# A change to a kernel

A Trainium2 kernel in Tile for eight cores. Each change is traced through the code before it is run; then its result is given, and at the end why.

## The inputs

From the reference program:

~~~python
D_MODEL = 1024
BATCH = 1
SEQ = 256
DEPTH = 1
DEC_BATCH = 1
DEC_SEQ = 1024
PAST_LEN = 128
GLA_HEADS = 4
GLA_DK = 64
GLA_DV = 128
GLA_QK_WIDTH = GLA_HEADS * GLA_DK
GLA_WIDTH = GLA_HEADS * GLA_DV
GLA_GATE_RANK = 16
GLA_GATE_TAU = 16.0
GLA_CHUNK = 64
RWKV_HEAD = 64
RWKV_WIDTH = D_MODEL - GLA_WIDTH
RWKV_HEADS = RWKV_WIDTH // RWKV_HEAD
RWKV_DECAY_RANK = 64
RWKV_AAA_RANK = 64
RWKV_GATE_RANK = 128
RWKV_GN_EPS = 64e-5
MIX_WIDTH = GLA_WIDTH + RWKV_WIDTH
GLA_SPLITS = (GLA_QK_WIDTH, GLA_QK_WIDTH, GLA_WIDTH, GLA_WIDTH, GLA_GATE_RANK, GLA_GATE_RANK)
RWKV_SPLITS = (RWKV_WIDTH, RWKV_WIDTH, RWKV_WIDTH, RWKV_DECAY_RANK, RWKV_DECAY_RANK, RWKV_AAA_RANK, RWKV_GATE_RANK)
GLA_COLS = sum(GLA_SPLITS)
RWKV_COLS = sum(RWKV_SPLITS)
IN_COLS = GLA_COLS + RWKV_COLS
D_FF = 2816
MEM_TOKENS = 256
MEM_HEADS = 4
MEM_HEAD_DIM = D_MODEL // MEM_HEADS
LN_EPS = 1e-5
DEEPNORM_ALPHA = (2.0 * DEPTH) ** 0.25
DEEPNORM_BETA = (8.0 * DEPTH) ** -0.25
~~~

## The kernel

This version passes the check below. Parts that the changes do not touch are left out, as marked.

~~~python
import math
import numpy as np
import ml_dtypes
from concourse import mybir
import concourse.bass as bass
ACT = mybir.ActivationFunctionType
ALU = mybir.AluOpType
BF = mybir.dt.bfloat16
F32 = mybir.dt.float32
HF = mybir.dt.float16
U16 = mybir.dt.uint16
P = 128
GROUPS = [list(range(8))]
ALPHA = 2.0 ** 0.25
NT = 164
NFF = 22
DECAY_SCALE = -math.exp(-0.5)
DUMP = None
def dump(name, ap):
    if DUMP is not None:
        DUMP(name, ap)
def input_shard_spec():
    return {}
def _consts():
    cols, parts, off = {}, [], 0
    def add(name, a):
        nonlocal off
        full = np.zeros((P, a.shape[1]), np.float32)
        full[: a.shape[0]] = a
        cols[name] = (off, a.shape[1])
        parts.append(full)
        off += a.shape[1]
# ... lines 33 to 56 left out
    for l in range(7):
        m = 1 << l
        lo = ((r // (2 * m) == c // (2 * m)) & ((r // m) % 2 == 1) & ((c // m) % 2 == 0)).astype(np.float32)
        add(f"lv{l}_0", lo)
        add(f"lv{l}_1", lo.T)
    return cols, np.concatenate(parts, 1).astype(ml_dtypes.bfloat16)
def kernel(tc, ins, outs):
    nc = tc.nc
    V, S, T, G = nc.vector, nc.scalar, nc.tensor, nc.gpsimd
    ccols, cdata = _consts()
    cdram = nc.inline_tensor(cdata, name="consts_tab")
    pm = np.ones((8, P, 2), np.float32)
    pm[0, :, 0] = 0
    pm[7, :, 1] = 0
    mdram = nc.inline_tensor(pm, name="edge_tab")
    pid = nc.sync.partition_id()
    from contextlib import ExitStack
    es = ExitStack()
    with es:
        pool = es.enter_context(tc.sbuf_pool(name="main", bufs=1))
        wpool = es.enter_context(tc.sbuf_pool(name="wts", bufs=1))
        psp = es.enter_context(tc.psum_pool(name="ps", bufs=1))
        def ps(shape, dt=F32, tag="ps", bufs=6):
            return psp.tile(shape, dt, name="ps_" + tag, tag=tag, bufs=bufs)
        def sb(shape, dt, name, tag=None, bufs=1):
            return pool.tile(shape, dt, name=name, tag=tag or name, bufs=bufs)
        def wtile(shape, name):
            return wpool.tile(shape, BF, name=name, tag="w", bufs=5)
        def mm(out, lhsT, rhs, start=True, stop=True, **kw):
            T.matmul(out, lhsT, rhs, start=start, stop=stop, **kw)
        xs = sb([P, 1024], BF, "xs", tag="sgS")
        xp = sb([36, 1024], BF, "xp", tag="sgP")
        X, XP = ins["x_sample"][0], ins["x_prompt"][0]
        nc.sync.dma_start(out=xs[:], in_=X[bass.ds(pid * 128, 128), :])
        nc.sync.dma_start(out=xp[1:33, :], in_=XP[bass.ds(pid * 32, 32), :])
        nc.sync.dma_start(out=xp[0:1, :], in_=XP[bass.ds((pid * 32 + 255) % 256, 1), :])
        nc.sync.dma_start(out=xp[33:34, :], in_=XP[bass.ds((pid * 32 + 32) % 256, 1), :])
        nc.sync.dma_start(out=xp[34:35, :], in_=X[bass.ds((pid * 128 + 1023) % 1024, 1), :])
        nc.sync.dma_start(out=xp[35:36, :], in_=X[bass.ds((pid * 128 + 128) % 1024, 1), :])
        ct = sb([P, cdata.shape[1]], BF, "consts")
        nc.scalar.dma_start(out=ct[:, 0:P], in_=cdram[:, 0:P])
        nc.scalar.dma_start(out=ct[:, P:], in_=cdram[:, P:])
        def C(name):
            o, n = ccols[name]
            return ct[:, o : o + n]
        edge = sb([P, 2], F32, "edge")
        nc.sync.dma_start(out=edge[:], in_=mdram[bass.ds(pid, 1), :, :].rearrange("o p c -> (o p) c"))
        def ffn_in_load(w, c):
            wt = wtile([P, 8, 2, 256], "win")
            for h in range(2):
                nc.sync.dma_start(
                    out=wt[:, :, h, :],
                    in_=w[:, h * 2816 + c * 256 : h * 2816 + (c + 1) * 256].rearrange("(k p) f -> p k f", p=P),
                )
            return wt
        ident = C("ident")
        identH = sb([P, P], HF, "identH")
        G.tensor_copy(identH[:], ident)
        va = sb([P, P], BF, "va")
        vb = sb([P, P], BF, "vb")
        V.memset(va[:], 0.0)
        V.memset(vb[:], 0.0)
        pcol = {}
        row = [0, 0]
        def vec(which, name, n=None):
            t = (va, vb)[which]
            ap = ins[name][tuple(slice(None) for _ in ins[name].shape)].flatten()
            n = n or ap.shape[0]
            k = n // P
            r0 = row[which]
            G.dma_start(out=t[r0 : r0 + k, :], in_=ap[0 : k * P].rearrange("(r c) -> r c", c=P))
            pcol[name] = (which, r0)
            row[which] += k
        for nme in ["ln_ffn1_g", "ln_ffn1_b", "mem_ln_g", "mem_ln_b", "ln_mix_g", "ln_mix_b", "ln_ca_g", "ln_ca_b",
                    "ln_ffn2_g", "ln_ffn2_b"]:
            vec(0, nme)
        for nme in ["rwkv_mu_prev", "rwkv_mu_next"]:
            ap = ins[nme][tuple(slice(None) for _ in ins[nme].shape)].flatten()
            r0 = row[1]
            G.dma_start(out=vb[r0 : r0 + 13, :], in_=ap[0:1664].rearrange("(r c) -> r c", c=P))
            G.dma_start(out=vb[r0 + 13 : r0 + 14, 0:64], in_=ap[1664:1728].rearrange("(r c) -> r c", c=64))
            G.dma_start(out=vb[r0 + 14 : r0 + 15, :], in_=ap[1728:1856].rearrange("(r c) -> r c", c=P))
            pcol[nme] = (1, r0)
            row[1] += 15
        for nme in ["rwkv_k_k", "rwkv_k_a", "rwkv_a0", "rwkv_r_k", "rwkv_lnx_g", "rwkv_lnx_b", "gla_norm_g"]:
            vec(1, nme)
        pva = sb([P, P], F32, "pva")
        pvb = sb([P, P], F32, "pvb")
        for t, o in ((va, pva), (vb, pvb)):
            pt = ps([P, P], BF)
            T.transpose(pt[:], t[:], ident)
            V.tensor_copy(o[:], pt[:])
        def pv(name, k=0, n=1, rows=slice(0, P)):
            which, r0 = pcol[name]
            return (pva, pvb)[which][rows, r0 + k : r0 + k + n]
        xT = sb([P, 8, NT], BF, "xT", tag="mixT")
        pt = ps([P, 8, P], BF)
        for k in range(8):
            T.transpose(pt[:, k, :], xs[:, k * P : (k + 1) * P], ident)
        V.tensor_copy(xT[:, :, 1:129], pt[:])
        pt = ps([P, 8, 36], BF)
        for k in range(8):
            T.transpose(pt[:, k, :], xp[:, k * P : (k + 1) * P], ident[0:36, 0:36])
        V.tensor_copy(xT[:, :, 130:164], pt[:, :, 0:34])
        V.tensor_copy(xT[:, :, 0:1], pt[:, :, 34:35])
        V.tensor_copy(xT[:, :, 129:130], pt[:, :, 35:36])
        def ffn(w_in, w_out, xin, n, zout):
            hT = sb([P, NFF, NT], HF, "hT")
            for c in range(11):
                wt = ffn_in_load(w_in, c)
                pg = ps([P, 2, n])
                pu = ps([P, 2, n])
                for which, pp in ((0, pg), (1, pu)):
                    for j in range(2):
                        for k in range(8):
                            mm(pp[:, j, :], wt[:, k, which, j * P : (j + 1) * P], xin(k), k == 0, k == 7)
                sg = sb([P, 2, n], HF, "sg", bufs=2)
                S.activation(sg[:], pg[:], ACT.Silu)
                V.tensor_tensor(hT[:, 2 * c : 2 * c + 2, 0:n], sg[:], pu[:], ALU.mult)
            for c in range(4):
                po = ps([P, 2, n])
                for j2 in range(2):
                    wt = wtile([P, NFF, P], "wout")
                    o = c * 256 + j2 * P
                    nc.sync.dma_start(out=wt[:], in_=w_out[:, o : o + P].rearrange("(j p) f -> p j f", p=P))
                    for j in range(NFF):
                        mm(po[:, j2, :], wt[:, j, :], hT[:, j, 0:n], j == 0, j == NFF - 1)
                zout(c, po)
        def layer_norm(z, n, g, b, out, eps):
            sq = sb([P, 8, NT], BF, "lnsq")
            for c in range(4):
                V.tensor_tensor(sq[:, 2 * c : 2 * c + 2, 0:n], z[:, 2 * c : 2 * c + 2, 0:n], z[:, 2 * c : 2 * c + 2, 0:n], ALU.mult)
            s1 = ps([P, n], tag="st", bufs=2)
            s2 = ps([P, n], tag="st", bufs=2)
            for k in range(8):
                mm(s1[:], C("ones1k"), z[:, k, 0:n], k == 0, k == 7)
            for k in range(8):
                mm(s2[:], C("ones1k"), sq[:, k, 0:n], k == 0, k == 7)
            mean = sb([P, NT], HF, "lnmean")
            msq = sb([P, NT], F32, "lnmsq")
            var = sb([P, NT], F32, "lnvar")
            rstd = sb([P, NT], HF, "lnrstd")
            V.tensor_copy(mean[:, 0:n], s1[:])
            S.activation(msq[:, 0:n], s1[:], ACT.Square)
            V.scalar_tensor_tensor(var[:, 0:n], s2[:], float(eps), msq[:, 0:n], ALU.add, ALU.subtract)
            V.tensor_scalar(var[:, 0:n], var[:, 0:n], float(eps), None, ALU.max)
            S.activation(var[:, 0:n], var[:, 0:n], ACT.Ln)
            S.activation(rstd[:, 0:n], var[:, 0:n], ACT.Exp, scale=-0.5)
            tt = sb([P, 8, NT], HF, "lnt", tag="lnsq")
            for c in range(4):
                sl = slice(2 * c, 2 * c + 2)
                V.tensor_tensor(tt[:, sl, 0:n], z[:, sl, 0:n], mean[:, 0:n].unsqueeze(1).broadcast_to([P, 2, n]), ALU.subtract)
                V.tensor_tensor(tt[:, sl, 0:n], tt[:, sl, 0:n], rstd[:, 0:n].unsqueeze(1).broadcast_to([P, 2, n]), ALU.mult)
                for k in range(2 * c, 2 * c + 2):
                    V.tensor_scalar(out(k), tt[:, k, 0:n], pv(g, k), pv(b, k), ALU.mult, ALU.add)
        z1 = sb([P, 8, NT], HF, "z")
        def z_ffn1(c, po):
            V.scalar_tensor_tensor(z1[:, 2 * c : 2 * c + 2, :], po[:], 0.5 / ALPHA, xT[:, 2 * c : 2 * c + 2, :], ALU.mult, ALU.add)
        ffn(ins["ffn1_w_in"][0], ins["ffn1_w_out"][0], lambda k: xT[:, k, :], NT, z_ffn1)
        x1T = sb([P, 8, NT], HF, "x1T")
        layer_norm(z1, NT, "ln_ffn1_g", "ln_ffn1_b", lambda k: x1T[:, k, :], 1e-5 / ALPHA ** 2)
        for col, e in ((0, 0), (130, 0), (129, 1), (163, 1)):
            V.tensor_scalar(x1T[:, :, col], x1T[:, :, col], edge[:, e : e + 1], None, ALU.mult)
        dump("x1T", x1T[:])
        mT = sb([P, 8, 512], HF, "mT", tag="hT")
        for s4 in range(4):
            src = (ins["mem_prompt"], ins["mem_sample"])[s4 // 2][0]
            mt = sb([P, 1024], BF, "memt", bufs=2)
            nc.sync.dma_start(out=mt[:], in_=src[(s4 % 2) * P : (s4 % 2 + 1) * P, :])
            st = sb([P, 2, 6], F32, "memst", bufs=2)
            for hh in range(2):
                V.bn_stats(st[:, hh, :], mt[:, hh * 512 : (hh + 1) * 512])
            ag = sb([P, 2], F32, "memag", bufs=2)
            V.bn_aggr(ag[:], st[:])
            V.tensor_scalar(ag[:, 1:2], ag[:, 1:2], 1e-5, None, ALU.add)
            S.activation(ag[:, 1:2], ag[:, 1:2], ACT.Ln)
            S.activation(ag[:, 1:2], ag[:, 1:2], ACT.Exp, scale=-0.5)
            mn = sb([P, 1024], HF, "memn", tag="la_ab", bufs=2)
            V.tensor_scalar(mn[:], mt[:], ag[:, 0:1], ag[:, 1:2], ALU.subtract, ALU.mult)
            pt = ps([P, 8, P], HF)
            for k in range(8):
                T.transpose(pt[:, k, :], mn[:, k * P : (k + 1) * P], identH)
            for k in range(8):
                V.tensor_scalar(mT[:, k, s4 * P : (s4 + 1) * P], pt[:, k, :], pv("mem_ln_g", k), pv("mem_ln_b", k), ALU.mult, ALU.add)
        wkv = sb([P, 8, 256], BF, "wkv", tag="bkbd")
        for hh in range(2):
            nc.sync.dma_start(
                out=wkv[:, :, hh * P : (hh + 1) * P],
                in_=ins["ca_w_kv"][0][:, bass.ds(hh * 1024 + pid * P, P)].rearrange("(k p) f -> p k f", p=P),
            )
        kvmine = sb([P, 1024], HF, "kvmine", tag="Ps")
        pk = ps([P, 512])
        for k in range(8):
            mm(pk[:], wkv[:, k, 0:P], mT[:, k, :], k == 0, k == 7)
        S.copy(kvmine[:, 0:512], pk[:])
        pk = ps([P, 4, P])
        for t4 in range(4):
            for k in range(8):
                mm(pk[:, t4, :], mT[:, k, t4 * P : (t4 + 1) * P], wkv[:, k, P : 2 * P], k == 0, k == 7)
        S.copy(kvmine[:, 512:1024], pk[:].rearrange("p a b -> p (a b)"))
        def broadcast(dst, src, sems_name, **kw):
            with tc.collective(replica_groups=GROUPS, shared_outs=[dst], sems=1) as cc:
                (recv,) = cc.sems
                inc = cc.remote_dma_broadcast_einops(dst, src, remote_sem=recv, **kw)
                cc.wait_inc(recv, inc, acquire=[dst])
        mw = ins["mix_w_in"][0]
        def wload(src, c0, n):
            wt = wtile([P, 8, 512], "wmix")
            nc.sync.dma_start(out=wt[:, :, 0:n], in_=src[:, c0 : c0 + n].rearrange("(k p) f -> p k f", p=P))
            return wt
        wup = sb([P, 2, 512], BF, "wup")
        G.memset(wup[:], 0.0)
        G.dma_start(out=wup[0:64, 0, :], in_=ins["rwkv_w_up_fwd"][0])
        G.dma_start(out=wup[64:128, 1, :], in_=ins["rwkv_w_up_bwd"][0])
        w0 = sb([P, 2, 512], BF, "w0")
        G.memset(w0[:], 0.0)
        G.dma_start(out=w0[0:1, 0, :], in_=ins["rwkv_w0_fwd"][:, :])
        G.dma_start(out=w0[0:1, 1, :], in_=ins["rwkv_w0_bwd"][:, :])
        gup = sb([32, 2, 256], BF, "gup")
        G.memset(gup[:], 0.0)
        G.dma_start(out=gup[0:16, 0, :], in_=ins["gla_gate_up_fwd"][0])
        G.dma_start(out=gup[16:32, 1, :], in_=ins["gla_gate_up_bwd"][0])
        gb0 = sb([32, 2, 256], BF, "gb0")
        G.memset(gb0[:], 0.0)
        G.dma_start(out=gb0[0:1, 0, :], in_=ins["gla_gate_b_fwd"][:, :])
        G.dma_start(out=gb0[0:1, 1, :], in_=ins["gla_gate_b_bwd"][:, :])
        aup = sb([64, 512], BF, "aup")
        G.dma_start(out=aup[:], in_=ins["rwkv_a_up"][0])
        gateup = sb([P, 512], BF, "gateup")
        G.dma_start(out=gateup[:], in_=ins["rwkv_g_up"][0])
# ... lines 287 to 289 left out
        V.tensor_scalar(cmu[:], cmu[:], -1.0, 1.0, ALU.mult, ALU.add)
        def proj(wt, c0, m):
            pp = ps([m, NT])
            for k in range(8):
                mm(pp[:], wt[:, k, c0 : c0 + m], x1T[:, k, :], k == 0, k == 7)
            return pp
        def shift(pp, m, idx, out):
            psb = sb([P, NT], HF, "sh_p", bufs=3)
            t0 = sb([P, NT], F32, "sh_0", bufs=3)
            S.copy(psb[0:m, :], pp[:])
            S.mul(t0[0:m, :], pp[:], cmu[0:m, idx : idx + 1])
            V.scalar_tensor_tensor(t0[0:m, 1:163], psb[0:m, 0:162], pvb[0:m, mp0 + idx : mp0 + idx + 1], t0[0:m, 1:163], ALU.mult, ALU.add)
            mnx = pvb[0:m, mn0 + idx : mn0 + idx + 1]
            V.scalar_tensor_tensor(out[:, 0:128], psb[0:m, 2:130], mnx, t0[0:m, 1:129], ALU.mult, ALU.add)
            V.scalar_tensor_tensor(out[:, 128:160], psb[0:m, 132:164], mnx, t0[0:m, 131:163], ALU.mult, ALU.add)
        wt = wtile([P, 8, 512], "wmix")
# ... lines 306 to 314 left out
        pp = proj(wt, 0, 32)
# ... lines 316 to 331 left out
        aT = sb([P, 4, 160], HF, "aT")
# ... lines 333 to 337 left out
        for i in range(4):
            pp = ps([P, 160])
            mm(pp[:], gateup[:, i * P : (i + 1) * P], gdT[:])
            V.tensor_copy(gateT[:, i, :], pp[:])
        def rw_block(c0, idx0, name):
            o = sb([P, 4, 160], HF, name)
            wt = wload(mw, 1568 + c0, 512)
            for i in range(4):
                shift(proj(wt, i * P, P), P, idx0 + i, o[:, i, :])
            return o
# ... lines 348 to 351 left out
        wt = wload(mw, 0, 512)
        for i in range(4):
            pp = proj(wt, i * P, P)
            S.mul(qkT[:, i, 0:128], pp[:, 1:129], 0.125 if i < 2 else 1.0)
            S.mul(qkT[:, i, 128:160], pp[:, 131:163], 0.125 if i < 2 else 1.0)
        vgT = sb([P, 4, 160], HF, "vgT")
        wt = wload(mw, 512, 512)
        for i in range(4):
            pp = proj(wt, i * P, P)
            S.copy(vgT[:, i, 0:128], pp[:, 1:129])
            S.copy(vgT[:, i, 128:160], pp[:, 131:163])
        ggn = sb([P, 4, 160], HF, "ggn")
        wt = wload(mw, 1024, 512)
        for i in range(4):
            pp = proj(wt, i * P, P)
            sgm = sb([P, NT], HF, "sgm", bufs=2)
            S.activation(sgm[:], pp[:], ACT.Sigmoid)
            V.scalar_tensor_tensor(ggn[:, i, 0:128], pp[:, 1:129], pv("gla_norm_g", i), sgm[:, 1:129], ALU.mult, ALU.mult)
            V.scalar_tensor_tensor(ggn[:, i, 128:160], pp[:, 131:163], pv("gla_norm_g", i), sgm[:, 131:163], ALU.mult, ALU.mult)
        kkT = sb([P, 4, 160], HF, "kkT")
        kq = sb([P, 4, 160], BF, "kq")
        for i in range(4):
            V.tensor_scalar(kkT[:, i, :], krT[:, i, :], pv("rwkv_k_k", i), None, ALU.mult)
        V.tensor_tensor(kq[:], kkT[:], kkT[:], ALU.mult)
        rn = sb([P, 4, 160], F32, "rn")
        for i in range(0, 4, 2):
            pp = ps([P, 2, 160])
            mm(pp[:], C("blk64"), kq[:, i : i + 2, :])
            V.tensor_scalar(rn[:, i : i + 2, :], pp[:], 1e-24, None, ALU.max)
        rnb = sb([P, 4, 160], F32, "rnb")
        S.activation(rn[:], rn[:], ACT.Ln, scale=2.0 ** 30)
        lnb = sb([P, 1], F32, "lnb")
        V.memset(lnb[:], 15.0 * math.log(2.0))
        S.activation(rnb[:], rn[:], ACT.Exp, scale=-0.5, bias=lnb[:])
        V.tensor_tensor(kkT[:], kkT[:], rnb[:], ALU.mult)
        k2T = sb([P, 4, 160], HF, "k2T")
        for i in range(4):
# ... lines 389 to 408 left out
        for d in range(2):
            for i in range(4):
# ... lines 411 to 416 left out
                E = sb([P, 322], BF, "E", bufs=2)
                E2 = sb([P, 160], BF, "E2", bufs=2)
                S.activation(E[:], pp[:], ACT.Exp, scale=DECAY_SCALE)
                S.activation(E2[:], pp[:, 0:160], ACT.Exp, scale=-DECAY_SCALE)
                V.tensor_tensor(ar[:, d, i, 1, :], rT[:, i, :], E[:, 0:160], ALU.mult)
                V.tensor_tensor(ar[:, d, i, 0, :], kkT[:, i, :], E[:, 160:320], ALU.mult)
                V.tensor_tensor(bt[:, d, i, :], nbT[:, i, :], E2[:], ALU.mult)
                V.tensor_tensor(kt[:, d, i, :], k2T[:, i, :], E2[:], ALU.mult)
                V.tensor_copy(rho[:, d, i, :], E[:, 320:322])
        sc = sb([P, 20, 4, P], HF, "sc")
        Tm = sb([P, 20, P], HF, "Tm")
        TT = sb([P, 20, P], HF, "TT")
        G.tensor_copy(Tm[:], ident.unsqueeze(1).broadcast_to([P, 20, P]))
        G.tensor_copy(TT[:], ident.unsqueeze(1).broadcast_to([P, 20, P]))
        def lvmask(l, d, n):
            return C(f"lv{l}_{d}").bitcast(U16).unsqueeze(1).broadcast_to([P, n, P])
        def evac_scores(u, d, pp):
            V.tensor_tensor(sc[:, u, :, :].rearrange("p a b -> p (a b)"), pp[:], C(f"smask{d}"), ALU.mult)
            V.copy_predicated(TT[:, u, :], C(f"lv0_{1 - d}").bitcast(U16), pp[:, 0:P])
        for d in range(2):
            for h in range(8):
                i, hp = h // 2, h % 2
                hs = slice(hp * 64, hp * 64 + 64)
                pp = ps([P, 512])
                pv4 = pp[:].rearrange("p (x y c) -> p x y c", x=2, y=2)
# ... lines 442 to 454 left out
        Bt = sb([P, 20, P], BF, "Bt")
        bk = sb([P, 2, 16, 64], BF, "bk")
        vtok = sb([P, 8, 64], HF, "vtok")
        vpu = sb([P, 2, 64], HF, "vpu")
        bkbd = sb([P, 2, 4, 4, 64], BF, "bkbd")
# ... lines 460 to 470 left out
        pt = ps([P, 4, P], HF)
# ... lines 472 to 474 left out
        pt = ps([P, 6, P], BF)
# ... lines 476 to 484 left out
        for d in range(2):
            V.tensor_copy(Bt[:, 16 + 2 * d : 18 + 2 * d, 0:64], pt[:, d * 3, :].rearrange("p (a b) -> p a b", a=2))
            for i in range(4):
                qs = slice(i * 32, i * 32 + 32)
                V.tensor_copy(bkbd[qs, :, 2 * d : 2 * d + 2, i, :], pt[qs, d * 3 + 1 : d * 3 + 3, :].rearrange("p q (a b) -> p q a b", a=2))
        def vunit(u):
            return vtok[:, u % 8, :] if u < 16 else vpu[:, u % 2, :]
        for g0 in range(0, 20, 8):
            n = min(8, 20 - g0)
            pp = ps([P, 8, 64])
            for u in range(g0, g0 + n):
                mm(pp[:, u - g0, :], sc[:, u, 1, :], vunit(u))
            S.copy(Bt[:, g0 : g0 + n, 64:128], pp[:, 0:n, :])
        Xb = sb([P, 20, P], HF, "Xb")
        groups = [(0, 4, 0), (8, 4, 1), (4, 4, 0), (12, 4, 1), (16, 2, 0), (18, 2, 1)]
        for l in range(7):
            for u0, n, d in groups:
                if u0 >= 16 and l >= 5:
                    continue
                px = ps([P, n, P])
                for u in range(u0, u0 + n):
                    mm(px[:, u - u0, :], sc[:, u, 0, :], Tm[:, u, :])
                if l == 0:
                    V.copy_predicated(Tm[:, u0 : u0 + n, :], lvmask(0, d, n), px[:])
                    continue
                S.copy(Xb[:, u0 : u0 + n, :], px[:])
                if l < 6 and not (u0 >= 16 and l == 4):
                    pa = ps([P, n, P])
                    for u in range(u0, u0 + n):
                        mm(pa[:, u - u0, :], TT[:, u, :], Xb[:, u, :])
                    V.copy_predicated(Tm[:, u0 : u0 + n, :], lvmask(l, d, n), pa[:])
                pb = ps([P, n, P])
                for u in range(u0, u0 + n):
                    mm(pb[:, u - u0, :], Xb[:, u, :], TT[:, u, :])
                V.copy_predicated(TT[:, u0 : u0 + n, :], lvmask(l, 1 - d, n), pb[:])
        WU = sb([P, 20, P], BF, "WU")
        for u0, n, d in groups:
            pp = ps([P, n, P])
            for u in range(u0, u0 + n):
                mm(pp[:, u - u0, :], TT[:, u, :], Bt[:, u, :])
            S.copy(WU[:, u0 : u0 + n, :], pp[:])
        laS = sb([P, 2, 256], HF, "laS")
        laP = sb([P, 2, 256], HF, "laP")
        G.memset(laP[:], 0.0)
        for src_, n, out_ in ((ggT[:, 0:128], 128, laS), (ggT[:, 128:160], 32, laP)):
            pp = ps([n, 2, 256])
            for d in range(2):
                mm(pp[:, d, :], src_, gup[:, d, :], True, False)
                mm(pp[:, d, :], C("row0")[0:32, 0:n], gb0[:, d, :], False, True)
            ab = sb([P, 2, 256], F32, "la_ab", bufs=2)
            S.activation(ab[0:n], pp[:], ACT.Abs)
            S.activation(ab[0:n], ab[0:n], ACT.Exp, scale=-1.0)
# ... lines 537 to 541 left out
        for d in range(2):
            for i in range(2):
# ... lines 544 to 548 left out
                E = sb([P, 162], BF, "Eg", bufs=2)
# ... lines 550 to 559 left out
        for hp in range(2):
# ... lines 561 to 573 left out
            for d in range(2):
                V.copy_predicated(gap_[:, hp, d, :], C(f"gpm{d}")[0:64, :].bitcast(U16), pp[:, d, :])
        kgt = sb([P, 2, 4, 64], BF, "kgt")
        vgt = sb([P, 4, P], HF, "vgt")
        pt = ps([P, 4, P], BF)
        pth = ps([P, 4, P], HF)
        for d in range(2):
            for i in range(2):
                T.transpose(pt[:, d * 2 + i, :], ktg[:, d, i, 0:128], ident)
        for i in range(4):
            T.transpose(pth[:, i, :], vgT[:, i, 0:128], identH)
        S.copy(kgt[:].rearrange("p a b c -> p (a b c)"), pt[:, 0:4, :].rearrange("p a b -> p (a b)"))
        S.copy(vgt[:], pth[:])
        kgb = sb([64, 2, 2, 2, 64], BF, "kgb")
        vgp = sb([64, 2, P], HF, "vgp")
        G.memset(kgb[:], 0.0)
        pt = ps([64, 2, P], BF)
        pth = ps([64, 2, P], HF)
        for i in range(2):
            qs = slice(i * 32, i * 32 + 32)
            for d in range(2):
                T.transpose(pt[qs, d, :], ktg[:, d, i, 128:160], ident)
            for hp in range(2):
                T.transpose(pth[qs, hp, :], vgT[:, 2 * i + hp, 128:160], identH)
        for i in range(2):
            qs = slice(i * 32, i * 32 + 32)
            V.tensor_copy(kgb[qs, :, :, i, :], pt[qs, 0:2, :].rearrange("p d (a b) -> p d a b", a=2))
        V.tensor_copy(vgp[:], pth[:])
        FS = 388
        send1 = sb([P, 8, FS], BF, "send1", tag="Tm")
        recv1 = sb([P, 8, FS], BF, "recv1", tag="TT")
        G.memset(send1[:, :, 387:388], 0.0)
        rid = sb([P, 8, 64], BF, "rid")
        for hp in range(2):
            G.tensor_copy(rid[hp * 64 : hp * 64 + 64, :, :], ident[hp * 64 : hp * 64 + 64, hp * 64 : hp * 64 + 64].unsqueeze(1).broadcast_to([64, 8, 64]))
        for sq_ in range(2):
            pm_ = ps([P, 8, 64])
            mm(pm_[:].rearrange("p a b -> p (a b)"), ident, rid[:].rearrange("p a b -> p (a b)"), True, True)
            pg_ = ps([P, 8, 64])
            for d in range(2):
                ds_ = slice(d * 64, d * 64 + 64)
                for h in range(8):
                    i, hp = h // 2, h % 2
                    u = d * 8 + h if sq_ == 0 else 16 + d * 2 + hp
                    btk = bk[:, 0, u, :] if sq_ == 0 else bkbd[:, 0, d * 2 + hp, i, :]
                    ktk = bk[:, 1, u, :] if sq_ == 0 else bkbd[:, 1, d * 2 + hp, i, :]
                    mm(pm_[ds_, h, :], WU[:, u, 0:64], btk, False, True, skip_group_check=True)
                    mm(pg_[ds_, h, :], btk, WU[:, u, 64:128], True, False)
                    mm(pg_[ds_, h, :], ktk, vunit(u), False, True)
# ... lines 623 to 648 left out
        QT = sb([P, 8, 160], BF, "QT", tag="Bt")
# ... lines 650 to 659 left out
        pp = ps([P, 2, 4, 32])
# ... lines 661 to 708 left out
        py = ps([P, 4, P])
# ... lines 710 to 731 left out
        po = ps([P, 4, P])
        pop = ps([P, 4, 32])
        for h in range(4):
            i, hp = h // 2, h % 2
            for d in range(2):
                mm(po[:, h, :], vgt[:, h, :], ga[:, hp, d, i, :], d == 0, False)
            mm(po[:, h, :], recv2[:, h * 2, 128:256], qsh[:, h, 0:128], False, True)
        for hp in range(2):
            for d in range(2):
                mm(pop[:].rearrange("p (i q) t -> p q i t", q=2)[:, hp], vgp[:, hp, :], gap_[:, hp, d, :].rearrange("p (a b) -> p a b", a=2), hp == 0 and d == 0, True, skip_group_check=True)
        for h in range(4):
            mm(pop[:, h, :], recv2[:, h * 2 + 1, 128:256], qsh[:, h, 128:160], False, True, skip_group_check=True)
        oT = sb([P, 4, 160], HF, "oT", tag="kkT")
        oq = sb([P, 4, 160], BF, "oq", tag="kq")
        S.copy(oT[:, :, 0:128], po[:])
        S.copy(oT[:, :, 128:160], pop[:])
        V.tensor_tensor(oq[:], oT[:], oT[:], ALU.mult)
        kvall = sb([P, 8, 1024], HF, "kvall", tag="sc")
        broadcast(kvall[:], kvmine[:], "kv", repeat="R p f -> S p R f")
        mixT = sb([P, 8, 160], HF, "mixT")
        lr = sb([P, 4, 160], F32, "lr", tag="rn")
        lrb = sb([P, 4, 160], HF, "lrb", tag="nbT")
        eps_t = sb([P, 2], F32, "eps_t")
        V.memset(eps_t[:, 0:1], 1e-5)
        V.memset(eps_t[:, 1:2], 64e-5)
# ... lines 757 to 784 left out
        dump("mixT", mixT[:])
        def square_proj(w, src, evac):
            for c in range(2):
                wt = wload(w, c * 512, 512)
                for j2 in range(2):
                    pp = ps([P, 2, 160])
                    for j in range(2):
                        for k in range(8):
                            mm(pp[:, j, :], wt[:, k, (j2 * 2 + j) * P : (j2 * 2 + j + 1) * P], src[:, k, :], k == 0, k == 7)
                    evac(c * 4 + j2 * 2, pp)
        z2 = sb([P, 8, NT], HF, "z")
        def z_mix(k0, pp):
            V.scalar_tensor_tensor(z2[:, k0 : k0 + 2, 0:128], pp[:, :, 0:128], 1.0 / ALPHA, x1T[:, k0 : k0 + 2, 1:129], ALU.mult, ALU.add)
            V.scalar_tensor_tensor(z2[:, k0 : k0 + 2, 128:160], pp[:, :, 128:160], 1.0 / ALPHA, x1T[:, k0 : k0 + 2, 131:163], ALU.mult, ALU.add)
# ... lines 799 to 804 left out
        Ps = sb([P, 4, 256], HF, "Ps")
# ... lines 806 to 830 left out
        PT = sb([P, 4, 2, 160], HF, "PT", tag="ar")
# ... lines 832 to 836 left out
        pt = ps([P, 2, P], HF)
# ... lines 838 to 851 left out
        z3 = sb([P, 8, NT], HF, "z")
        def z_ca(k0, pp):
            V.scalar_tensor_tensor(z3[:, k0 : k0 + 2, 0:160], pp[:], 1.0 / ALPHA, x2T[:, k0 : k0 + 2, :], ALU.mult, ALU.add)
        square_proj(ins["ca_w_o"][0], oaT, z_ca)
# ... lines 856 to 858 left out
        z4 = sb([P, 8, NT], HF, "z")
        def z_ffn2(c, po):
            V.scalar_tensor_tensor(z4[:, 2 * c : 2 * c + 2, 0:160], po[:], 0.5 / ALPHA, x3T[:, 2 * c : 2 * c + 2, :], ALU.mult, ALU.add)
        ffn(ins["ffn2_w_in"][0], ins["ffn2_w_out"][0], lambda k: x3T[:, k, :], 160, z_ffn2)
# ... lines 863 to 866 left out
        pt = ps([P, 8, P], HF)
        for k in range(8):
            T.transpose(pt[:, k, :], x4T[:, k, 0:128], identH)
        S.copy(ys[:], pt[:].rearrange("p a b -> p (a b)"))
        pt = ps([32, 8, P], HF)
        for k in range(8):
            T.transpose(pt[:, k, :], x4T[:, k, 128:160], identH)
        V.tensor_copy(yp[:], pt[:].rearrange("p a b -> p (a b)"))
        ysa = sb([P, 8, 1024], BF, "ysa", tag="sc")
        yph = [wpool.tile([32, 8, 512], BF, name=f"ypa{i}", tag="w", bufs=5) for i in range(2)]
        with tc.collective(replica_groups=GROUPS, shared_outs=[ysa[:], yph[0][:], yph[1][:]], sems=3) as cc:
            i1 = cc.remote_dma_broadcast_einops(ysa[:], ys[:], remote_sem=cc.sems[0], repeat="R p f -> S p R f")
            i2 = [cc.remote_dma_broadcast_einops(yph[i][:], yp[:, i * 512 : i * 512 + 512], remote_sem=cc.sems[1 + i], repeat="R p f -> S p R f") for i in range(2)]
            cc.wait_inc(cc.sems[0], i1, acquire=[ysa[:]])
            for i in range(2):
                cc.wait_inc(cc.sems[1 + i], i2[i], acquire=[yph[i][:]])
        nc.sync.dma_start(out=outs[1][0].rearrange("(r p) f -> p r f", p=P), in_=ysa[:])
        for i in range(2):
            nc.scalar.dma_start(out=outs[0][0][:, i * 512 : i * 512 + 512].rearrange("(r p) f -> p r f", p=32), in_=yph[i][:])
~~~

## The check

Each version is built for the chip and then run in the instruction-level simulator with its race detector on. The run must end, and the outputs must be finite and agree with the reference within bounds. A version can fail by a data race, a semaphore race, a deadlock, NaN or inf, wrong values, a read of memory that it has not written, or a refusal by the build. The simulator fills memory that was never written with NaN and refuses most reads of bytes that still belong to an earlier tile. Tile gives a tile its slot at its first write; tiles of one tag take their slots in the order in which the code first writes them, while other ready work may be reordered; a deadlock over slots is found when the kernel is built.

## Change 1, to the kernel above

~~~diff
--- before.py
+++ after.py
@@ -70,6 +70,7 @@
     pm[7, :, 1] = 0
     mdram = nc.inline_tensor(pm, name="edge_tab")
     pid = nc.sync.partition_id()
+    pida = nc.scalar.partition_id()
     from contextlib import ExitStack
     es = ExitStack()
     with es:
@@ -88,19 +89,19 @@
         xp = sb([36, 1024], BF, "xp", tag="sgP")
         X, XP = ins["x_sample"][0], ins["x_prompt"][0]
         nc.sync.dma_start(out=xs[:], in_=X[bass.ds(pid * 128, 128), :])
-        nc.sync.dma_start(out=xp[1:33, :], in_=XP[bass.ds(pid * 32, 32), :])
-        nc.sync.dma_start(out=xp[0:1, :], in_=XP[bass.ds((pid * 32 + 255) % 256, 1), :])
-        nc.sync.dma_start(out=xp[33:34, :], in_=XP[bass.ds((pid * 32 + 32) % 256, 1), :])
-        nc.sync.dma_start(out=xp[34:35, :], in_=X[bass.ds((pid * 128 + 1023) % 1024, 1), :])
-        nc.sync.dma_start(out=xp[35:36, :], in_=X[bass.ds((pid * 128 + 128) % 1024, 1), :])
         ct = sb([P, cdata.shape[1]], BF, "consts")
         nc.scalar.dma_start(out=ct[:, 0:P], in_=cdram[:, 0:P])
+        nc.scalar.dma_start(out=xp[1:33, :], in_=XP[bass.ds(pida * 32, 32), :])
+        nc.scalar.dma_start(out=xp[0:1, :], in_=XP[bass.ds((pida * 32 + 255) % 256, 1), :])
+        nc.scalar.dma_start(out=xp[33:34, :], in_=XP[bass.ds((pida * 32 + 32) % 256, 1), :])
+        nc.scalar.dma_start(out=xp[34:35, :], in_=X[bass.ds((pida * 128 + 1023) % 1024, 1), :])
+        nc.scalar.dma_start(out=xp[35:36, :], in_=X[bass.ds((pida * 128 + 128) % 1024, 1), :])
         nc.scalar.dma_start(out=ct[:, P:], in_=cdram[:, P:])
         def C(name):
             o, n = ccols[name]
             return ct[:, o : o + n]
         edge = sb([P, 2], F32, "edge")
-        nc.sync.dma_start(out=edge[:], in_=mdram[bass.ds(pid, 1), :, :].rearrange("o p c -> (o p) c"))
+        nc.scalar.dma_start(out=edge[:], in_=mdram[bass.ds(pida, 1), :, :].rearrange("o p c -> (o p) c"))
         def ffn_in_load(w, c):
             wt = wtile([P, 8, 2, 256], "win")
             for h in range(2):
@@ -142,10 +143,6 @@
             vec(1, nme)
         pva = sb([P, P], F32, "pva")
         pvb = sb([P, P], F32, "pvb")
-        for t, o in ((va, pva), (vb, pvb)):
-            pt = ps([P, P], BF)
-            T.transpose(pt[:], t[:], ident)
-            V.tensor_copy(o[:], pt[:])
         def pv(name, k=0, n=1, rows=slice(0, P)):
             which, r0 = pcol[name]
             return (pva, pvb)[which][rows, r0 + k : r0 + k + n]
@@ -160,9 +157,11 @@
         V.tensor_copy(xT[:, :, 130:164], pt[:, :, 0:34])
         V.tensor_copy(xT[:, :, 0:1], pt[:, :, 34:35])
         V.tensor_copy(xT[:, :, 129:130], pt[:, :, 35:36])
-        def ffn(w_in, w_out, xin, n, zout):
+        def ffn(w_in, w_out, xin, n, zout, hooks={}):
             hT = sb([P, NFF, NT], HF, "hT")
             for c in range(11):
+                if c in hooks:
+                    hooks[c]()
                 wt = ffn_in_load(w_in, c)
                 pg = ps([P, 2, n])
                 pu = ps([P, 2, n])
@@ -175,12 +174,14 @@
                 V.tensor_tensor(hT[:, 2 * c : 2 * c + 2, 0:n], sg[:], pu[:], ALU.mult)
             for c in range(4):
                 po = ps([P, 2, n])
+                wts = []
+                for hh in range(2):
+                    wt = wtile([P, 11, 256], "wout")
+                    nc.sync.dma_start(out=wt[:], in_=w_out[hh * 1408 : hh * 1408 + 1408, c * 256 : c * 256 + 256].rearrange("(j p) f -> p j f", p=P))
+                    wts.append(wt)
                 for j2 in range(2):
-                    wt = wtile([P, NFF, P], "wout")
-                    o = c * 256 + j2 * P
-                    nc.sync.dma_start(out=wt[:], in_=w_out[:, o : o + P].rearrange("(j p) f -> p j f", p=P))
                     for j in range(NFF):
-                        mm(po[:, j2, :], wt[:, j, :], hT[:, j, 0:n], j == 0, j == NFF - 1)
+                        mm(po[:, j2, :], wts[j // 11][:, j % 11, j2 * P : (j2 + 1) * P], hT[:, j, 0:n], j == 0, j == NFF - 1)
                 zout(c, po)
         def layer_norm(z, n, g, b, out, eps):
             sq = sb([P, 8, NT], BF, "lnsq")
@@ -209,20 +210,26 @@
                 V.tensor_tensor(tt[:, sl, 0:n], tt[:, sl, 0:n], rstd[:, 0:n].unsqueeze(1).broadcast_to([P, 2, n]), ALU.mult)
                 for k in range(2 * c, 2 * c + 2):
                     V.tensor_scalar(out(k), tt[:, k, 0:n], pv(g, k), pv(b, k), ALU.mult, ALU.add)
-        z1 = sb([P, 8, NT], HF, "z")
-        def z_ffn1(c, po):
-            V.scalar_tensor_tensor(z1[:, 2 * c : 2 * c + 2, :], po[:], 0.5 / ALPHA, xT[:, 2 * c : 2 * c + 2, :], ALU.mult, ALU.add)
-        ffn(ins["ffn1_w_in"][0], ins["ffn1_w_out"][0], lambda k: xT[:, k, :], NT, z_ffn1)
-        x1T = sb([P, 8, NT], HF, "x1T")
-        layer_norm(z1, NT, "ln_ffn1_g", "ln_ffn1_b", lambda k: x1T[:, k, :], 1e-5 / ALPHA ** 2)
-        for col, e in ((0, 0), (130, 0), (129, 1), (163, 1)):
-            V.tensor_scalar(x1T[:, :, col], x1T[:, :, col], edge[:, e : e + 1], None, ALU.mult)
-        dump("x1T", x1T[:])
-        mT = sb([P, 8, 512], HF, "mT", tag="hT")
-        for s4 in range(4):
-            src = (ins["mem_prompt"], ins["mem_sample"])[s4 // 2][0]
-            mt = sb([P, 1024], BF, "memt", bufs=2)
-            nc.sync.dma_start(out=mt[:], in_=src[(s4 % 2) * P : (s4 % 2 + 1) * P, :])
+        mT = sb([P, 8, 512], HF, "mT", tag="sc")
+        wkv = sb([P, 8, 256], BF, "wkv", tag="bkbd")
+        kvmine = sb([P, 1024], HF, "kvmine", tag="Ps")
+        memt = [sb([P, 1024], BF, f"memt{i}", tag=("Tm", "TT", "Xb", "Bt")[i]) for i in range(4)]
+        def mem_load():
+            for s4 in range(4):
+                src = (ins["mem_prompt"], ins["mem_sample"])[s4 // 2][0]
+                nc.sync.dma_start(out=memt[s4][:], in_=src[(s4 % 2) * P : (s4 % 2 + 1) * P, :])
+            for hh in range(2):
+                nc.sync.dma_start(
+                    out=wkv[:, :, hh * P : (hh + 1) * P],
+                    in_=ins["ca_w_kv"][0][:, bass.ds(hh * 1024 + pid * P, P)].rearrange("(k p) f -> p k f", p=P),
+                )
+        def params():
+            for t, o in ((va, pva), (vb, pvb)):
+                pt = ps([P, P], BF)
+                T.transpose(pt[:], t[:], ident)
+                V.tensor_copy(o[:], pt[:])
+        def mem_norm(s4):
+            mt = memt[s4]
             st = sb([P, 2, 6], F32, "memst", bufs=2)
             for hh in range(2):
                 V.bn_stats(st[:, hh, :], mt[:, hh * 512 : (hh + 1) * 512])
@@ -231,29 +238,35 @@
             V.tensor_scalar(ag[:, 1:2], ag[:, 1:2], 1e-5, None, ALU.add)
             S.activation(ag[:, 1:2], ag[:, 1:2], ACT.Ln)
             S.activation(ag[:, 1:2], ag[:, 1:2], ACT.Exp, scale=-0.5)
-            mn = sb([P, 1024], HF, "memn", tag="la_ab", bufs=2)
+            mn = sb([P, 1024], HF, "memn", tag=("WU", "bk")[s4 % 2])
             V.tensor_scalar(mn[:], mt[:], ag[:, 0:1], ag[:, 1:2], ALU.subtract, ALU.mult)
             pt = ps([P, 8, P], HF)
             for k in range(8):
-                T.transpose(pt[:, k, :], mn[:, k * P : (k + 1) * P], identH)
+                T.transpose(pt[:, k, :], mn[:, k * P : (k + 1) * P], identH[:])
             for k in range(8):
                 V.tensor_scalar(mT[:, k, s4 * P : (s4 + 1) * P], pt[:, k, :], pv("mem_ln_g", k), pv("mem_ln_b", k), ALU.mult, ALU.add)
-        wkv = sb([P, 8, 256], BF, "wkv", tag="bkbd")
-        for hh in range(2):
-            nc.sync.dma_start(
-                out=wkv[:, :, hh * P : (hh + 1) * P],
-                in_=ins["ca_w_kv"][0][:, bass.ds(hh * 1024 + pid * P, P)].rearrange("(k p) f -> p k f", p=P),
-            )
-        kvmine = sb([P, 1024], HF, "kvmine", tag="Ps")
-        pk = ps([P, 512])
-        for k in range(8):
-            mm(pk[:], wkv[:, k, 0:P], mT[:, k, :], k == 0, k == 7)
-        S.copy(kvmine[:, 0:512], pk[:])
-        pk = ps([P, 4, P])
-        for t4 in range(4):
+        def mem_kv():
+            pk = ps([P, 512])
             for k in range(8):
-                mm(pk[:, t4, :], mT[:, k, t4 * P : (t4 + 1) * P], wkv[:, k, P : 2 * P], k == 0, k == 7)
-        S.copy(kvmine[:, 512:1024], pk[:].rearrange("p a b -> p (a b)"))
+                mm(pk[:], wkv[:, k, 0:P], mT[:, k, :], k == 0, k == 7)
+            S.copy(kvmine[:, 0:512], pk[:])
+            pk = ps([P, 4, P])
+            for t4 in range(4):
+                for k in range(8):
+                    mm(pk[:, t4, :], mT[:, k, t4 * P : (t4 + 1) * P], wkv[:, k, P : 2 * P], k == 0, k == 7)
+            S.copy(kvmine[:, 512:1024], pk[:].rearrange("p a b -> p (a b)"))
+        hooks1 = {3: mem_load, 5: params, 10: mem_kv}
+        for s4 in range(4):
+            hooks1[6 + s4] = lambda s4=s4: mem_norm(s4)
+        z1 = sb([P, 8, NT], HF, "z")
+        def z_ffn1(c, po):
+            V.scalar_tensor_tensor(z1[:, 2 * c : 2 * c + 2, :], po[:], 0.5 / ALPHA, xT[:, 2 * c : 2 * c + 2, :], ALU.mult, ALU.add)
+        ffn(ins["ffn1_w_in"][0], ins["ffn1_w_out"][0], lambda k: xT[:, k, :], NT, z_ffn1, hooks1)
+        x1T = sb([P, 8, NT], HF, "x1T")
+        layer_norm(z1, NT, "ln_ffn1_g", "ln_ffn1_b", lambda k: x1T[:, k, :], 1e-5 / ALPHA ** 2)
+        for col, e in ((0, 0), (130, 0), (129, 1), (163, 1)):
+            V.tensor_scalar(x1T[:, :, col], x1T[:, :, col], edge[:, e : e + 1], None, ALU.mult)
+        dump("x1T", x1T[:])
         def broadcast(dst, src, sems_name, **kw):
             with tc.collective(replica_groups=GROUPS, shared_outs=[dst], sems=1) as cc:
                 (recv,) = cc.sems
@@ -368,6 +381,8 @@
             S.activation(sgm[:], pp[:], ACT.Sigmoid)
             V.scalar_tensor_tensor(ggn[:, i, 0:128], pp[:, 1:129], pv("gla_norm_g", i), sgm[:, 1:129], ALU.mult, ALU.mult)
             V.scalar_tensor_tensor(ggn[:, i, 128:160], pp[:, 131:163], pv("gla_norm_g", i), sgm[:, 131:163], ALU.mult, ALU.mult)
+        kvall = sb([P, 8, 1024], HF, "kvall", tag="hT")
+        broadcast(kvall[:], kvmine[:], "kv", repeat="R p f -> S p R f")
         kkT = sb([P, 4, 160], HF, "kkT")
         kq = sb([P, 4, 160], BF, "kq")
         for i in range(4):
@@ -430,9 +445,20 @@
         G.tensor_copy(TT[:], ident.unsqueeze(1).broadcast_to([P, 20, P]))
         def lvmask(l, d, n):
             return C(f"lv{l}_{d}").bitcast(U16).unsqueeze(1).broadcast_to([P, n, P])
+        def half(ap, l, par):
+            return ap.rearrange("p u (b q m) -> p u b q m", q=2, m=1 << l)[:, :, :, par, :]
+        def lvh(l, d, par, n):
+            v = C(f"lv{l}_{d}").bitcast(U16).rearrange("p (b q m) -> p b q m", q=2, m=1 << l)[:, :, par, :]
+            return v.unsqueeze(1).broadcast_to([P, n, 64 >> l, 1 << l])
         def evac_scores(u, d, pp):
-            V.tensor_tensor(sc[:, u, :, :].rearrange("p a b -> p (a b)"), pp[:], C(f"smask{d}"), ALU.mult)
-            V.copy_predicated(TT[:, u, :], C(f"lv0_{1 - d}").bitcast(U16), pp[:, 0:P])
+            dst = sc[:, u, :, :].rearrange("p a b -> p (a b)")
+            V.copy_predicated(half(TT[:, u : u + 1, :], 0, 1 - d), lvh(0, 1 - d, 1 - d, 1), half(pp[:, 0:P].unsqueeze(1), 0, 1 - d))
+            if u % 2 == 0:
+                V.tensor_tensor(dst, pp[:], C(f"smask{d}"), ALU.mult)
+            else:
+                raw = sb([P, 512], HF, "scr", tag="la_ab", bufs=2)
+                S.copy(raw[:], pp[:])
+                G.tensor_tensor(dst, raw[:], C(f"smask{d}"), ALU.mult)
         for d in range(2):
             for h in range(8):
                 i, hp = h // 2, h % 2
@@ -496,27 +522,41 @@
                 mm(pp[:, u - g0, :], sc[:, u, 1, :], vunit(u))
             S.copy(Bt[:, g0 : g0 + n, 64:128], pp[:, 0:n, :])
         Xb = sb([P, 20, P], HF, "Xb")
+        G.memset(Xb[:], 0.0)
+        tgroups = [[(0, 8, 0)], [(8, 8, 1)], [(16, 2, 0), (18, 2, 1)]]
+        for l in range(7):
+            for parts in tgroups:
+                if parts[0][0] >= 16 and l >= 5:
+                    continue
+                last = l == 6 or (parts[0][0] >= 16 and l == 4)
+                nn = sum(p_[1] for p_ in parts)
+                u00 = parts[0][0]
+                def tview(t):
+                    return t[:].rearrange("p u (b m) -> p u b m", m=1 << l)
+                px = ps([P, nn, 64])
+                for u0, n, d in parts:
+                    for u in range(u0, u0 + n):
+                        mm(px[:, u - u00, :], sc[:, u, 0, :], half(Tm[:, u : u + 1, :], l, d)[:, 0])
+                if l == 0:
+                    for u0, n, d in parts:
+                        V.copy_predicated(half(Tm[:, u0 : u0 + n, :], l, d), lvh(l, d, d, n), tview(px)[:, u0 - u00 : u0 - u00 + n])
+                    continue
+                for u0, n, d in parts:
+                    S.copy(half(Xb[:, u0 : u0 + n, :], l, d), tview(px)[:, u0 - u00 : u0 - u00 + n])
+                if not last:
+                    pa = ps([P, nn, 64])
+                    for u0, n, d in parts:
+                        for u in range(u0, u0 + n):
+                            mm(pa[:, u - u00, :], TT[:, u, :], half(Xb[:, u : u + 1, :], l, d)[:, 0])
+                pb = ps([P, nn, 64])
+                for u0, n, d in parts:
+                    for u in range(u0, u0 + n):
+                        mm(pb[:, u - u00, :], Xb[:, u, :], half(TT[:, u : u + 1, :], l, 1 - d)[:, 0])
+                for u0, n, d in parts:
+                    if not last:
+                        V.copy_predicated(half(Tm[:, u0 : u0 + n, :], l, d), lvh(l, d, d, n), tview(pa)[:, u0 - u00 : u0 - u00 + n])
+                    V.copy_predicated(half(TT[:, u0 : u0 + n, :], l, 1 - d), lvh(l, 1 - d, 1 - d, n), tview(pb)[:, u0 - u00 : u0 - u00 + n])
         groups = [(0, 4, 0), (8, 4, 1), (4, 4, 0), (12, 4, 1), (16, 2, 0), (18, 2, 1)]
-        for l in range(7):
-            for u0, n, d in groups:
-                if u0 >= 16 and l >= 5:
-                    continue
-                px = ps([P, n, P])
-                for u in range(u0, u0 + n):
-                    mm(px[:, u - u0, :], sc[:, u, 0, :], Tm[:, u, :])
-                if l == 0:
-                    V.copy_predicated(Tm[:, u0 : u0 + n, :], lvmask(0, d, n), px[:])
-                    continue
-                S.copy(Xb[:, u0 : u0 + n, :], px[:])
-                if l < 6 and not (u0 >= 16 and l == 4):
-                    pa = ps([P, n, P])
-                    for u in range(u0, u0 + n):
-                        mm(pa[:, u - u0, :], TT[:, u, :], Xb[:, u, :])
-                    V.copy_predicated(Tm[:, u0 : u0 + n, :], lvmask(l, d, n), pa[:])
-                pb = ps([P, n, P])
-                for u in range(u0, u0 + n):
-                    mm(pb[:, u - u0, :], Xb[:, u, :], TT[:, u, :])
-                V.copy_predicated(TT[:, u0 : u0 + n, :], lvmask(l, 1 - d, n), pb[:])
         WU = sb([P, 20, P], BF, "WU")
         for u0, n, d in groups:
             pp = ps([P, n, P])
@@ -584,7 +624,7 @@
             T.transpose(pth[:, i, :], vgT[:, i, 0:128], identH)
         S.copy(kgt[:].rearrange("p a b c -> p (a b c)"), pt[:, 0:4, :].rearrange("p a b -> p (a b)"))
         S.copy(vgt[:], pth[:])
-        kgb = sb([64, 2, 2, 2, 64], BF, "kgb")
+        kgb = sb([64, 2, 2, 2, 64], BF, "kgb", tag="kkT")
         vgp = sb([64, 2, P], HF, "vgp")
         G.memset(kgb[:], 0.0)
         pt = ps([64, 2, P], BF)
@@ -603,7 +643,7 @@
         send1 = sb([P, 8, FS], BF, "send1", tag="Tm")
         recv1 = sb([P, 8, FS], BF, "recv1", tag="TT")
         G.memset(send1[:, :, 387:388], 0.0)
-        rid = sb([P, 8, 64], BF, "rid")
+        rid = sb([P, 8, 64], BF, "rid", tag="aT")
         for hp in range(2):
             G.tensor_copy(rid[hp * 64 : hp * 64 + 64, :, :], ident[hp * 64 : hp * 64 + 64, hp * 64 : hp * 64 + 64].unsqueeze(1).broadcast_to([64, 8, 64]))
         for sq_ in range(2):
@@ -746,8 +786,6 @@
         S.copy(oT[:, :, 0:128], po[:])
         S.copy(oT[:, :, 128:160], pop[:])
         V.tensor_tensor(oq[:], oT[:], oT[:], ALU.mult)
-        kvall = sb([P, 8, 1024], HF, "kvall", tag="sc")
-        broadcast(kvall[:], kvmine[:], "kv", repeat="R p f -> S p R f")
         mixT = sb([P, 8, 160], HF, "mixT")
         lr = sb([P, 4, 160], F32, "lr", tag="rn")
         lrb = sb([P, 4, 160], HF, "lrb", tag="nbT")
@@ -880,6 +918,7 @@
             cc.wait_inc(cc.sems[0], i1, acquire=[ysa[:]])
             for i in range(2):
                 cc.wait_inc(cc.sems[1 + i], i2[i], acquire=[yph[i][:]])
-        nc.sync.dma_start(out=outs[1][0].rearrange("(r p) f -> p r f", p=P), in_=ysa[:])
-        for i in range(2):
-            nc.scalar.dma_start(out=outs[0][0][:, i * 512 : i * 512 + 512].rearrange("(r p) f -> p r f", p=32), in_=yph[i][:])
+        with tc.If(pid == 0):
+            nc.sync.dma_start(out=outs[1][0].rearrange("(r p) f -> p r f", p=P), in_=ysa[:])
+            for i in range(2):
+                nc.sync.dma_start(out=outs[0][0][:, i * 512 : i * 512 + 512].rearrange("(r p) f -> p r f", p=32), in_=yph[i][:])
~~~

### Trace

1. Hunks in order.
- `pida = nc.scalar.partition_id()`; the five `xp` loads and the `edge` load move from the sync queue to the scalar queue.
- The `pva`/`pvb` transposes become `params()`. `ffn` gains `hooks`. `wout` tiles become two `[P, 11, 256]` halves.
- Memory work moves into ffn1 as hooks 3 to 10. `mT` takes tag "sc", `memt` takes Tm/TT/Xb/Bt, and `memn` takes WU/bk.
- `kvall` and its broadcast move earlier, to tag "hT".
- `half`, `lvh`, and `evac_scores` with a new fp16 tile `scr` (tag "la_ab") and a GpSimd multiply.
- The inversion loop works on 64 columns, with `Xb` memset to zero.
- `kgb` takes tag "kkT", `rid` takes tag "aT".
- Output DMAs go under `tc.If(pid == 0)`.

2. Loads. Do the moved DMAs write the same bytes? `xp` rows are 1..32, 0, 33, 34 and 35, with offsets as before but from `pida`. For core 0, `(0*32+255)%256 = 255`; for core 7, `(7*32+32)%256 = 0`. Plain loads from ACT are HWDGE in the Trainium skill's DMA page. The transposes that read `xp` go through tile dependencies, so the queue does not matter.

3. `wout`. Half hh holds rows hh*1408 to hh*1408+1407, and 1408 = 11*128. At j=0 the operand is `wts[0][:, 0]`; at j=11 it is `wts[1][:, 0]`, rows 1408..1535, which is `hT` index 11; at j=21 it is `wts[1][:, 10]`. Columns `j2*P` inside `c*256` match the old `o`. Bytes are 11*256*2 = 5632, below the 8192 of `win`. Two of the five slots are taken per c, so the two live halves fit.

4. Hooks. Is anything read before it is written? `params` runs at c=5; `mem_norm(0..3)` at c=6..9 reads `pv("mem_ln_g")`; `mem_load` ran at c=3; `mem_kv` at c=10 reads all four quarters of `mT`. The next printed `pv` user is `layer_norm`, after ffn1. `memn` alternates WU, bk, WU, bk: the third waits for the first one's transposes, which need nothing later. Every name has a writer ahead of its reader.

5. Tags. `mT` is 8192 bytes in "sc" (20480) and its last reader is `mem_kv`; `sc` is written much later. `memt` tiles are 2048 bytes in 5120-byte slots, last read in `mem_norm`. `kvall` (16384) enters "hT" after ffn1's `hT` and before ffn2's. `kvmine` stays in "Ps" until the broadcast reads it, and `Ps` comes later. `rid` (1024) follows `aT` (1280); `kgb` (1024) sits between `kkT` and `oT`. The readers of `kgb` are in left-out lines, so only the printed order is closed. Space: "hT" grows from 8192 to 16384, while two `memt` buffers (4096), `rid` and `kgb` go; about +2 KiB, and the total cannot be formed here.

6. Column halves. For l, m = 2^l, mask `lv{l}_0` is nonzero at odd row blocks and even column blocks; `lv{l}_1` is its transpose. So `Tm` changes only in columns of parity d, and `TT`, masked by 1-d, only in parity 1-d. These are what `half(..., l, d)` and `half(..., l, 1 - d)` pick. At l=0, b=64 and m=1; at l=3, b=8 and m=8; at l=6, b=1 and m=64. Always 64 columns.

7. Does `pb` need the columns of `Xb` that are not written? Row r of `pb` uses column r of `Xb`. The `TT` mask for d=0 has even row blocks, parity d, which are exactly the written ones. Other columns hold zeros from `G.memset(Xb[:], 0.0)` or finite values of earlier levels, and feed rows that the mask drops. `pa` and `pb` both read the old `TT`, as in the old order. The `last` condition equals the old one negated.

8. PSUM and shapes. `px`, `pa`, `pb` are [P,8,64] fp32 = 2048 bytes, one bank each, three of six buffers. Each matmul starts and stops its own columns; the PSUM page says `first_mm` clears bits, not data, so neighbours survive. The copy_predicated operands have three free dimensions. A matmul output [P,64] meets a moving operand [P, 64>>l, 1<<l]; the counts agree at 64, and the Trainium skill does not say how the builder compares their forms.

9. `evac_scores`. The half write of `TT` at l=0 reads `pp` in columns of parity 1-d, where the mask lies, so it equals the old full write. For even u, the multiply still takes fp32 PSUM. For odd u:
`raw = sb([P, 512], HF, "scr", tag="la_ab", bufs=2)`, `S.copy(raw[:], pp[:])`, `G.tensor_tensor(dst, raw[:], C(f"smask{d}"), ALU.mult)`.
GpSimd touches SBUF only, so PSUM access is legal, and the two `scr` slots rotate over ten units. The new fact is that unmasked scores are now stored in fp16 before the mask acts. Can they exceed 65504?

10. Ranges. `S.activation(E[:], pp[:], ACT.Exp, scale=DECAY_SCALE)` gives decay at the query and `E2` with `-DECAY_SCALE` gives its inverse at the key. `ar` carries E, `bt` and `kt` carry E2. A score at query t and key s thus carries exp(0.6065*(c_s - c_t)) per channel, with c a running gate sum (the lines forming it are left out). On the kept side the factor is at most 1. On the side that the mask removes it is above 1 and grows with distance.

11. Numbers. If the gate is a sigmoid near 0.5, 127 tokens give 127*0.5*0.6065 = 38.5, and e^38.5 is about 5e16. At a gate near 0.27 the exponent is about 21, or 1e9; at 0.12 it is 9, or about 1e4, which fits. The storage of `E` and `E2` in bfloat16, amid many fp16 tiles, is in line with a range past fp16. The old code multiplied these by zero in fp32, which is finite (even gate 1 gives e^77, about 3e33), and only then rounded to fp16 `sc`.

12. Consequence. An fp16 copy of 5e16 is inf, and inf times a mask zero is NaN in `sc[:, u]` for odd u below 16. Units 1, 3, 5, … are sample units of 128 tokens; the 32-token prompt units reach only about 10 in the exponent. `mm(px..., sc[:, u, 0, :], ...)` then carries NaN into `px`, `Tm`, `Xb` and the outputs. The `smask` values themselves are in left-out lines, but a mask product is what the old line did. What remains open is the gate size, set by `rwkv_w0` inputs not printed.

13. Output. `tc.If(pid == 0)` holds only sync DMAs and `pid` is a sync value. Cores 1 to 7 no longer store; whether their outputs are compared cannot be read from the printed lines. All cores still take part in the collective before the If, so no wait there loses its sender.

14. Weighing. The halved inversion, the hooks and the tag moves close on their printed lines. The fp16 `raw` copy ahead of the mask is the gravest: NaN is expected wherever the gates are not small. The matmul operand form, the space and the one-core output are lesser doubts. The forecast is NaN from `S.copy(raw[:], pp[:])` followed by the multiply by zero.

Verdict before the run: it produces NaN or inf (chance of passing: 37 in 100).

### Result

The version produced NaN or inf.

~~~text
concourse.bass_interp.WorkerFailure: Worker process crashed during simulation: 2 (exit code 1)
Worker 2 raised bass_rust.NonfiniteError: scr_1730 has 4533 nonfinite elements, 6.91680908203125%
~~~

## Trying a fix

Steps 9 to 12 found this fault. `scr_1730` is a `raw` tile on worker 2, and 4533 of its 128*512 = 65536 elements give the 6.9168%. The product needs an operand with the range of `pp`; F32 supplies it and keeps the GpSimd multiply.

~~~diff
--- before.py
+++ after.py
@@ -457,5 +457,5 @@
                 V.tensor_tensor(dst, pp[:], C(f"smask{d}"), ALU.mult)
             else:
-                raw = sb([P, 512], HF, "scr", tag="la_ab", bufs=2)
+                raw = sb([P, 512], F32, "scr", tag="la_ab", bufs=2)
                 S.copy(raw[:], pp[:])
                 G.tensor_tensor(dst, raw[:], C(f"smask{d}"), ALU.mult)
~~~

`S.copy` now keeps every finite score of `pp`, so the mask zero gives zero before the result is rounded to fp16 in `sc`, as in the old line. The tile takes 512*4 = 2048 bytes, equal to `ab` in the same tag, so space does not grow. What remains is a second fault behind the first: the halved inversion, the early `kvall` broadcast, or outputs stored by core 0 alone. These weigh moderately, since the build already passed. Chance of passing: 82 in 100.

The patched version passed the check.

The run confirms that `scr` stays finite in F32, so the scores in `pp` were finite, and that the halved inversion, early broadcast and one-core output pass together with the repair; none was tested alone, and the patched version was not run on a chip. The patch cures the fault: the mask now acts before rounding to fp16. It keeps the whole change and gives up only the fp16 form of `raw`.

## Why change 1 failed

The rule is the range of fp16: its largest finite value is 65504, and a mask cannot restore an element that a conversion has already turned into inf. It follows from the dtypes in the code. Before the change, `V.tensor_tensor(dst, pp[:], C(f"smask{d}"), ALU.mult)` protected the odd units too, since it took fp32 `pp` and rounded only the masked product.

A chip would be harmed as well if its fp16 conversion overflows as the simulator's did; no chip run shows it.

The trace in hindsight. The trace's forecast was right. Steps 9 to 12 decided it, and they hold in the cause they give: fp16 storage ahead of the mask. The run stopped earlier than the place where step 12 puts the NaN, at the `scr` tile itself, before any value in `sc` was reported. The gate size was assumed, and the score matmuls, the `smask` values and the gate sums lie in left-out lines, so the size of the exponent stays likely rather than shown. Step 5 gives the `memt` tiles 5120-byte slots, which is false for the tags Tm and TT: `send1` and `recv1` take 8*388*2 = 6208 bytes there, and a slot has the size of the largest tile of its tag. The `memt` tiles fit either way. The patched version keeps the matmul operand form, the slot sizes in bytes and the one-core output, so the lesser doubts of step 14 close for this check.

To carry over. When a change puts a low-precision copy between a matmul result and its mask, check the range of the entries that the mask would discard, because a zero in the mask does not remove an inf.
